# A change to a kernel

A Trainium2 kernel in Tile. Each change is traced through the code before it is run; then its result is given, and at the end why.

## The inputs

From the reference program:

~~~python
D_MODEL = 1024
BATCH = 1
SEQ = 128
DEPTH = 1
DEC_BATCH = 1
DEC_SEQ = 512
PAST_LEN = 128
GRID_W = 64
N_HEADS = 8
HEAD_DIM = 64
V_DIM = 2 * HEAD_DIM
D_ATTN = N_HEADS * 2 * HEAD_DIM
N_POOL_GROUPS = 4
POOL_WINDOWS = (2, 4, 8, 16)
D_POOL = D_MODEL // 2
POOL_GROUP_DIM = D_POOL // N_POOL_GROUPS
D_FF = 2816
CONV_W = 3
ROPE_BASE = 10000.0
Q_BLOCK = 128
EPS = 1e-6
D_IN = D_POOL + 3 * D_ATTN + 2 * D_MODEL
kernel_name = "hybrid_pool_diffattn_prefix_dit_step"
_drawn_inputs = setup_inputs
def setup_inputs(seed: int = 0) -> dict:
    key = jax.random.key(seed)
    ks = jax.random.split(key, 26)
    nrm = jax.random.normal
    f32 = jnp.float32
    return {
        "x_prompt": nrm(ks[0], (BATCH, SEQ, D_MODEL), f32),
        "x_sample": nrm(ks[1], (DEC_BATCH, DEC_SEQ, D_MODEL), f32),
        "cache_k": nrm(ks[2], (DEC_BATCH, DEPTH, PAST_LEN, N_HEADS, 2, HEAD_DIM), f32),
        "cache_v": nrm(ks[3], (DEC_BATCH, DEPTH, PAST_LEN, N_HEADS, V_DIM), f32),
        "c": nrm(ks[4], (DEC_BATCH, D_MODEL), f32),
        "c_ctx": nrm(ks[5], (D_MODEL,), f32),
        "w_ada": nrm(ks[6], (DEPTH, D_MODEL, 6 * D_MODEL), f32) * D_MODEL ** -0.5,
        "b_ada": nrm(ks[7], (DEPTH, 6 * D_MODEL), f32) * 0.01,
        "w_in": nrm(ks[8], (DEPTH, D_MODEL, D_IN), f32) * D_MODEL ** -0.5,
        "w_pool": nrm(ks[9], (DEPTH, N_POOL_GROUPS, POOL_GROUP_DIM, POOL_GROUP_DIM), f32) * POOL_GROUP_DIM ** -0.5,
        "pool_scale": 1.0 + 0.1 * nrm(ks[10], (DEPTH, D_POOL), f32),
        "w_proj_a": nrm(ks[11], (DEPTH, D_POOL, D_MODEL), f32) * D_POOL ** -0.5,
        "w_proj_b": nrm(ks[12], (DEPTH, D_ATTN, D_MODEL), f32) * D_ATTN ** -0.5,
        "w_out": nrm(ks[13], (DEPTH, D_MODEL, D_MODEL), f32) * D_MODEL ** -0.5,
        "lam_q1": nrm(ks[14], (DEPTH, HEAD_DIM), f32) * 0.1,
        "lam_k1": nrm(ks[15], (DEPTH, HEAD_DIM), f32) * 0.1,
        "lam_q2": nrm(ks[16], (DEPTH, HEAD_DIM), f32) * 0.1,
        "lam_k2": nrm(ks[17], (DEPTH, HEAD_DIM), f32) * 0.1,
        "subln_w": 1.0 + 0.1 * nrm(ks[18], (DEPTH, V_DIM), f32),
        "norm1_w": 1.0 + 0.1 * nrm(ks[19], (DEPTH, D_MODEL), f32),
        "norm2_w": 1.0 + 0.1 * nrm(ks[20], (DEPTH, D_MODEL), f32),
        "w_ffn_in": nrm(ks[21], (DEPTH, D_MODEL, 2 * D_FF), f32) * D_MODEL ** -0.5,
        "ffn_conv_w": nrm(ks[22], (DEPTH, CONV_W, D_FF), f32) * CONV_W ** -0.5,
        "ffn_conv_b": nrm(ks[23], (DEPTH, D_FF), f32) * 0.01,
        "w_ffn_out": nrm(ks[24], (DEPTH, D_FF, D_MODEL), f32) * D_FF ** -0.5,
        "final_norm_w": 1.0 + 0.1 * nrm(ks[25], (D_MODEL,), f32),
    }
def setup_inputs(seed=0):
    import zlib
    import numpy as np
    out = dict(_drawn_inputs(seed))
    spreads = {}
    factors = {'b_ada': 3.771,
     'lam_q1': 200.0,
     'ffn_conv_b': 8.0,
     'cache_k': 3.519,
     'cache_v': 3.011,
     'lam_q2': 5.131}
    for name, (base, spread) in spreads.items():
        noise = np.random.default_rng([zlib.crc32(name.encode()), seed]).standard_normal(out[name].shape)
        drawn = base * np.exp(spread * noise) if base else spread * noise
        out[name] = __import__('jax').numpy.asarray(drawn.astype(out[name].dtype))
    for name, factor in factors.items():
        out[name] = (out[name] * factor).astype(out[name].dtype)
    return out
~~~

## The kernel

This version passes the check below. Parts that the changes do not touch are left out, as marked.

~~~python
import math
from contextlib import ExitStack
import numpy as np
import concourse.bass as bass
import concourse.tile as tile
from concourse import mybir
from concourse._compat import with_exitstack
from concourse.masks import make_identity
F32 = mybir.dt.float32
F32R = mybir.dt.float32r
AF = mybir.ActivationFunctionType
ALU = mybir.AluOpType
AX = mybir.AxisListType
PSUM = bass.MemoryType.PSUM
P = 128
D = 1024
KD = D // P
LAT = 512
PRO = 128
TOK = LAT + PRO
HALF = TOK // 2
NT = TOK // P
NH = 8
HD = 64
NG = 4
FF = 2816
NF = FF // P
GRID_W = 64
EPS = 1e-6
LAM_INIT = 0.8 - 0.6 * math.exp(-0.3 * 0)
COL_U, COL_Q, COL_K, COL_V, COL_G = 0, 512, 1536, 2560, 3584
V_C, V_CC, V_N1, V_N2, V_PS, V_CW, V_CB, V_SUB, V_END = 0, 8, 16, 24, 32, 36, 102, 124, 125
# ... lines 33 to 52 left out
    pick = np.zeros((40, NH, P), np.float32)
# ... lines 54 to 58 left out
def trunk_kernel(ctx: ExitStack, tc: tile.TileContext, a: dict, o: list):
# ... lines 60 to 69 left out
    w_pa, w_pb, w_out = a["w_proj_a"][0], a["w_proj_b"][0], a["w_out"][0]
    w_fi, w_fo = a["w_ffn_in"][0], a["w_ffn_out"][0]
# ... lines 72 to 74 left out
    def y_rows(t):
        return y_sample[t * P:(t + 1) * P, :] if t < 4 else y_prompt
    const = ctx.enter_context(tc.tile_pool(name="const", bufs=1))
    wpool = ctx.enter_context(tc.tile_pool(name="wpool", bufs=4))
    res = ctx.enter_context(tc.tile_pool(name="res", bufs=1))
# ... lines 80 to 84 left out
        return psS.tile([P, 2, 512], F32, tag="S", name=name)
    def bankP(name):
        return psP.tile([P, 2, 512], F32, tag="P", name=name)
    def bank2(name):
        turn[0] += 1
        return bankP(name) if turn[0] % 3 == 0 else bankS(name)
    def bank1(name):
        return psB.tile([P, 512], F32, tag="B", name=name)
    def f(ap):
        return ap.bitcast(F32)
    def two(ap):
        return ap.rearrange("p (b n) -> p b n", b=2)
    def wload(src, shape, name, eng=nc.vector):
# ... lines 98 to 100 left out
        nc.sync.dma_start(rv.rearrange("p (a b) -> p a b", a=shape[0]), src)
        hi = wpool.tile([P, 1024], F32R, tag="whi", name=f"whi_{name}")
        lo = wpool.tile([P, 1024], F32R, tag="wlo", name=f"wlo_{name}")
        nc.scalar.copy(hi[:, :n], rv)
        eng.tensor_tensor(lo[:, :n], rv, f(hi[:, :n]), ALU.subtract)
        return (hi[:, :n].rearrange("p (a b) -> p a b", a=shape[0]),
                lo[:, :n].rearrange("p (a b) -> p a b", a=shape[0]))
    def wcols(w, c0, ncol, k0, nk, name, eng=nc.vector):
# ... lines 109 to 142 stand in the diff
    vcol = const.tile([P, V_END], F32, tag="vcol", name="vcol")
    sc = const.tile([P, 2, KD], F32, tag="silu", name="silu")
    cst = const.tile([P, KD, 4], F32R, tag="cst", name="cst")
    rcp = const.tile([P, NG, 2, 8], F32, tag="rcp", name="rcp")
    neglam = const.tile([P, 1], F32, tag="neglam", name="neglam")
    sub8 = const.tile([P, 1], F32, tag="sub8", name="sub8")
    modc = {n: const.tile([P, KD, 2], F32, tag=n, name=n) for n in ("sc1", "sh1", "sc2", "sh2")}
    hT = [res.tile([P, KD, TOK], F32R, tag=f"r{i}", name=f"hT{i}") for i in range(2)]
# ... lines 151 to 155 left out
    def put(which, ps, js):
        if which in ("sh1", "sh2"):
            put_shift(modc[which], ps, js)
        else:
            put_scale(modc[which], V_N1 if which == "sc1" else V_N2, ps, js)
    def ada_acc(pool, col, hf, name):
        c0 = col + hf * 512
        acc = pool.tile([P, 2, 512], F32, tag="acc", name=f"acc_{name}{hf}", bufs=2)
        nc.gpsimd.memset(acc, 0.0)
        for c in range(2):
            nc.sync.dma_start(acc[0:1, c, :], b_ada[:, c0:c0 + 512])
        for u in range(4):
            raw = wpool.tile([P, 2, 512], F32, tag="raw", name=f"raw_{name}{hf}{u}", bufs=3)
            nc.sync.dma_start(raw, w_ada[2 * u * P:(2 * u + 2) * P, c0:c0 + 512].rearrange("(k p) n -> p k n", p=P))
            for ki in range(2):
                for c in range(2):
# ... lines 172 to 194 stand in the diff
        nc.vector.reciprocal(r, r)
        return r
    with tc.tile_pool(name="boot", bufs=1, reuse_waits="tile") as boot:
        chunks = [("sh1", 0, 0), ("sc1", D, 0), ("sh1", 0, 1), ("sc1", D, 1)]
        NATIVE = {("sh1", 0): (0, 1, 2, 3)}
        POOLED = {}
        BOOT = "x0 x1 01 x2 01 x3 01 x4 01 11 v 0 11 11 11 1 21"
        vc_ = boot.tile([16, P], F32, tag="vc", name="vc")
        vr = boot.tile([V_END - 16, P], F32, tag="vr", name="vr")
# ... lines 204 to 206 left out
        for t in range(NT):
            xn.append(boot.tile([P, D], F32, tag="xn", name=f"xn{t}", bufs=NT))
# ... lines 209 to 230 left out
            hi = wpool.tile([P, 4, 256], F32R, tag="whi", name=f"whi_qk{i}")
            lo = wpool.tile([P, 4, 256], F32R, tag="wlo", name=f"wlo_qk{i}")
# ... lines 233 to 235 left out
        for which, col, hf in chunks:
            arow[which, hf] = boot.tile([5, 512], F32, tag="rows", name=f"rows_{which}{hf}", bufs=4)
# ... lines 238 to 258 left out
        def x_norm(t):
            junk = boot.tile([P, D], F32, tag="junk", name=f"junk{t}")
            ss = boot.tile([P, 1], F32, tag="ss", name=f"ss{t}", bufs=NT)
            nc.scalar.activation(junk, xn[t], AF.Square, accum_out=ss)
            rr = rstd_of(boot, ss, f"n1_{t}")
            nc.vector.tensor_scalar(xn[t], xn[t], rr, None, ALU.mult)
        def x_turn(t):
            pt = bankS(f"pt{t}")
            for j in range(KD):
                tr(pt[:, j // 4, (j % 4) * P:(j % 4 + 1) * P], xn[t][:, j * P:(j + 1) * P])
# ... lines 269 to 275 stand in the diff
            rows = arow[which, hf]
            ps = bank1(f"ps_{which}{hf}")
            native, pooled = NATIVE.get((which, hf), ()), POOLED.get((which, hf), ())
            parts = {}
            for u in range(4):
                raw = araw[which, hf, u]
                if u in native:
                    parts[u] = ((cck, raw),)
                    continue
                if hf:
                    wh, wl = [boot.tile([P, 2, 512], F32R, tag=t, name=f"{t}_{which}{hf}{u}", bufs=n)
                              for t, n in (("xn", NT), ("araw", 16))]
                else:
                    wh, wl = [wpool.tile([P, 2, 512], F32R, tag=t, name=f"{t}_{which}{hf}{u}") for t in ("whi", "wlo")]
# ... lines 290 to 292 left out
            order = [u for u in range(4) if u not in pooled] + [u for u in pooled]
# ... lines 294 to 312 left out
        def run(gen, n=9):
# ... lines 314 to 318 left out
        pinned[0] = True
# ... lines 320 to 326 left out
        pinned[0] = False
# ... lines 328 to 346 left out
    hp_ = hctx.enter_context(tc.tile_pool(name="hp", bufs=1, reuse_waits="tile", side="right"))
    PADW = 8 + LAT + 16 + PRO + 8
    U = {}
    onecol = hp_.tile([P, 79], F32R, tag="onecol", name="onecol")
    nc.vector.tensor_scalar(onecol, ident[:, 0:1].to_broadcast([P, 79]), 0.0, None, ALU.mult)
    nc.vector.tensor_copy(onecol[:, 39:40], one)
    ssq = hp_.tile([40, HALF], F32, tag="ssq", name="ssq")
# ... lines 354 to 364 stand in the diff
        CK, CV = {}, {}
        def cache_load(kind, i):
            src, dst, n = {"ck": (cache_k, CK, 2), "cv": (cache_v, CV, 1)}[kind]
            dst[i] = att.tile([P, 256], F32, tag=kind, name=f"{kind}{i}", bufs=n)
            nc.sync.dma_start(dst[i], src[:, i * 256:(i + 1) * 256])
        def load_attention():
            nc.sync.dma_start(cos, a["k_cos"])
# ... lines 372 to 386 left out
        def rope(ps, name, scale):
# ... lines 388 to 391 left out
            nc.vector.stream_shuffle(sh, y, SHUF)
            nc.gpsimd.tensor_tensor(y, y, cos, ALU.mult)
            nc.vector.tensor_tensor(sh, sh, sin, ALU.mult)
            nc.vector.tensor_tensor(y, y, sh, ALU.add)
            return y_
        def q_load(h):
# ... lines 398 to 411 stand in the diff
                ps = bank(f"psq{h}")
                yield from proj_steps(ps, w, hT)
            y = rope(ps, f"q{h}", 0.125)
            qd = [att.tile([P, TOK], F32R, tag=f"qd{m}", name=f"qd{m}_{h}") for m in range(2)]
            ql = att.tile([P, TOK], F32R, tag="ql", name=f"ql{h}")
            for r, o, t in MAPS(qd):
                nc.scalar.copy(t[r], y[r])
                nc.vector.tensor_tensor(ql[r], y[r], f(t[r]), ALU.subtract)
                nc.gpsimd.tensor_copy(t[o], f(t[r]))
            Q[h] = qd, ql
        def MAPS(pair):
            lo, hi = slice(0, HD), slice(HD, P)
            return (lo, hi, pair[0]), (hi, lo, pair[1])
        def k_tiles(h):
            K[h] = [hp_.tile([P, KEYS], F32R, tag=f"ks{m}", name=f"ks{m}_{h}", bufs=2) for m in range(2)]
# ... lines 427 to 442 left out
                nk = att.tile([P, P], F32, tag="nk", name=f"nk{h}", bufs=1)
# ... lines 444 to 451 left out
        def k_part(h, ps=None):
            if ps is None:
                w = weights("k", h)
                ps = bankP(f"psk{h}")
                yield from proj_steps(ps, w, hT)
            y = rope(ps, f"k{h}", 1.0)
            k_split(h, y, slice(P, KEYS))
            Y[h] = y
        def v_load(hp):
            return [wcols(w_in, COL_V + hp * 256, 256, 4 * i, 4, f"v{hp}{i}") for i in range(2)]
        def v_part(hp):
            w = weights("v", hp)
            c0 = hp * 256
            vp = [[att.tile([P, n, 256], F32R, tag=f"v{i}{j}", name=f"v{i}{j}_{hp}", bufs=1)
                   for j, n in enumerate((1, 2, 2, 1))] for i in range(2)]
            V[hp] = [[x[0][:, 0, :], x[1][:, 0, :], x[1][:, 1, :], x[2][:, 0, :], x[2][:, 1, :], x[3][:, 0, :]]
                     for x in vp]
            nc.scalar.copy(vp[0][0][:, 0, :], CV[hp])
            nc.vector.tensor_tensor(vp[1][0][:, 0, :], CV[hp], f(vp[0][0][:, 0, :]), ALU.subtract)
            for j, ts in enumerate(((0, 1), (2, 3), (4,))):
                pair = bank1(f"psv{hp}{j}").rearrange("p (t n) -> p t n", t=2)
                for t in ts:
                    for k in range(KD):
                        wh, wl = w[k // 4]
# ... lines 476 to 483 stand in the diff
                    nc.scalar.copy(nv, ps[:, 0, :])
# ... lines 485 to 490 stand in the diff
            mm(out, qd[m][:, q0:q0 + P], k[:, k0:k0 + n], True, False)
            mm(out, ql[r, q0:q0 + P], k[r, k0:k0 + n], False, True)
        def attend(h, t, m):
            name = f"{h}{t}"
            if m == 0:
                Z[h, t] = [att.tile([P, 2], F32, tag=x, name=f"{x}_{name}", bufs=4) for x in ("z", "nm")]
# ... lines 497 to 506 left out
            for i, s, n, bufs in maps:
                nc.vector.tensor_reduce(nm[:, i:i + 1], s, AX.XY, ALU.max, negate=True)
                p = att.tile([P, n], F32, tag=f"p{i}{n}", name=f"p{i}_{name}", bufs=bufs)
                nc.scalar.activation(p.rearrange("p (b n) -> p b n", b=s.shape[1]), s, AF.Exp,
                                     bias=nm[:, i:i + 1], accum_out=z[:, i:i + 1])
# ... lines 512 to 564 left out
        def u_part(g):
            w = weights("u", g)
            ps = bankP(f"psu{g}")
            yield from proj_steps(ps, w, hT)
            u = hp_.tile([P, PADW], F32, tag=("ks0", "ks1", "u2", "u3")[g], name=f"u{g}", bufs=2 if g < 2 else 1)
            nc.gpsimd.memset(u, 0.0)
            nc.scalar.copy(u[:, 8:8 + HALF], ps[:, 0, :HALF])
            nc.scalar.copy(u[:, 8 + HALF:8 + LAT], ps[:, 1, :LAT - HALF])
            nc.scalar.copy(u[:, 24 + LAT:24 + LAT + PRO], ps[:, 1, LAT - HALF:HALF])
            U[g] = u
        def u_pool(g):
# ... lines 576 to 578 left out
            for i in range(g + 1):
                s2 = att.tile([P, PADW], F32, tag="rsh", name=f"s{g}{i}")
                eng.tensor_tensor(s2[:, :n - step], s[:, :n - step], s[:, step:n], ALU.add)
                s, n, step = s2, n - step, step * 2
# ... lines 583 to 595 left out
        Q, K, V, Y, Z, A, TT, PO, SQ = {}, {}, {}, {}, {}, {}, {}, {}, {}
# ... lines 597 to 599 left out
        need += [("u", g) for g in range(NG)]
        loads = {"q": q_load, "k": k_load, "v": v_load, "u": u_load}
        W = {}
        def weights(kind, i):
            n = need.index((kind, i))
            for st in need[n:n + 2]:
# ... lines 606 to 658 stand in the diff
        k_tiles(0)
        between(-1, bankP)
        each(q_part(0, qk0[0]))
# ... lines 662 to 706 stand in the diff
        mrg = mctx.enter_context(tc.tile_pool(name="mrg", bufs=1, reuse_waits="tile"))
        on = [mrg.tile([P, NH, TOK], F32R, tag=f"on{i}", name=f"on{i}") for i in range(2)]
        mix = [mrg.tile([P, NG, TOK], F32R, tag=f"mix{i}", name=f"mix{i}") for i in range(2)]
        tmp = mctx.enter_context(tc.tile_pool(name="mtmp", bufs=4, reuse_waits="tile"))
        G = {}
        def gate_load(j, i):
            return wcols(w_in, COL_G + i * D + j * P, P, 0, KD, f"g{i}{j}")
        def gate_proj(j, i):
            ps = bank2(f"ps_g{i}{j}")
            proj(ps, gate_load(j, i), hT, KD)
            G[j, i] = ps
        def gate_sig(j, i):
            s = tmp.tile([P, TOK], F32, tag="t1", name=f"sg{i}{j}")
            nc.scalar.activation(two(s), G[j, i][:, :, :HALF], AF.Sigmoid)
            return s
        with tc.tile_pool(name="pmix", bufs=1, reuse_waits="tile") as pmx:
            praw = wpool.tile([P, 1024], F32, tag="raw", name="pick_raw", bufs=3)
            nc.sync.dma_start(praw[:40, :], a["k_pick"])
            pick_ = wpool.tile([P, 1024], F32R, tag="whi", name="pick")
            nc.scalar.copy(pick_[:40, :], praw[:40, :])
            pick = pick_[:40, :].rearrange("p (h j) -> p h j", h=NH)
            rh = pmx.tile([40, HALF], F32R, tag="rh", name="rh")
            rl = pmx.tile([40, HALF], F32R, tag="rl", name="rl")
            def head_scales():
                rr = ssq
                nc.scalar.activation(rr, ssq, AF.Sqrt, bias=eps[:40], scale=1.0 / P)
                nc.vector.reciprocal(rr, rr)
                nc.scalar.copy(rh, rr)
                nc.vector.tensor_tensor(rl, rr, f(rh), ALU.subtract)
            def head_norm(h):
                y = pmx.tile([P, TOK], F32, tag="t0", name=f"on32_{h}", bufs=2)
                for b in range(2):
# ... lines 739 to 760 stand in the diff
                    bs = slice(b * HALF, (b + 1) * HALF)
                    pm = bank1(f"pm{g}{b}")[:, :HALF]
                    mm3(pm, wh[:, g, :], wl[:, g, :], ah[:, 0, bs], al[:, 0, bs], True, True)
                    nc.scalar.activation(mix[0][:, g, bs], pm, AF.Copy, scale=ps_)
# ... lines 765 to 824 stand in the diff
        woB = [wo.tile([P, 3, D], F32R, tag=f"woB{i}", name=f"woB{i}") for i in range(2)]
        def wo_of(i, k):
            return woA[i][:, k, :] if k < 5 else woB[i][:, k - 5, :]
        for k in range(KD):
            raw = wpool.tile([P, 1024], F32, tag="raw", name=f"raw_wo{k}", bufs=3)
# ... lines 830 to 858 stand in the diff
                    if j % 2:
# ... lines 860 to 867 stand in the diff
    nc.gpsimd.dma_start(fw, a["final_norm_w"].unsqueeze(0).broadcast_to([P, D]))
    GRP = 11
    def gate2():
# ... lines 871 to 886 stand in the diff
        nc.scalar.copy(two(av), pa[:, :, :HALF])
        nc.scalar.activation(two(cv), pa[:, :, :HALF], AF.Identity, bias=vcol[:, V_CB + i:V_CB + i + 1], scale=w[1])
        for s0, s1 in ((0, LAT), (LAT, TOK)):
            nc.vector.scalar_tensor_tensor(cv[:, s0 + 1:s1], av[:, s0:s1 - 1], w[0], cv[:, s0 + 1:s1],
                                           ALU.mult, ALU.add)
            nc.vector.scalar_tensor_tensor(cv[:, s0:s1 - 1], av[:, s0 + 1:s1], w[2], cv[:, s0:s1 - 1],
                                           ALU.mult, ALU.add)
        nc.scalar.activation(cv, cv, AF.Silu)
# ... lines 895 to 913 stand in the diff
        gB = [ffn.tile([P, GRP - 8, TOK], F32R, tag=f"gB{i}", name=f"gB{g}{i}", bufs=1) for i in range(2)]
        def g_of(i, j):
            return gA[i][:, j, :] if j < 8 else gB[i][:, j - 8, :]
        for j in range(GRP):
            ffn_tile(g * GRP + j, g_of(0, j), g_of(1, j))
            next(later, None)
# ... lines 920 to 928 stand in the diff
            blocks = [[u] for u in units]
            if last:
                blocks = blocks[:-3] + [units[-3:]]
            hs = slice(hf * 512, hf * 512 + 512)
            for blk in blocks:
                w = {}
                for u, n in blk:
                    wh, wl = wcols(w_fo, hf * 512, 512, g * GRP + u, n, f"fo{g}{hf}{u}")
                    for j in range(n):
# ... lines 938 to 953 stand in the diff
_OUTS = [(1, PRO, D), (1, LAT, D), (1, 1, PRO, NH, 2, HD), (1, 1, PRO, NH, P)]
def kernel(**inputs):
    import concourse.bacc as _bacc
    from concourse.bass_utils import run_bass_kernel_spmd as _run
    nc = _bacc.Bacc("TRN2", target_bir_lowering=False, num_devices=1)
    arrays, args = {}, {}
# ... lines 960 to 969 left out
~~~

## The check

Each version is built for the chip and then run in the instruction-level simulator with its race detector on. The run must end, and the outputs must be finite and agree with the reference within bounds. A version can fail by a data race, a semaphore race, a deadlock, NaN or inf, wrong values, a read of memory that it has not written, or a refusal by the build. The simulator fills memory that was never written with NaN and refuses most reads of bytes that still belong to an earlier tile. Tile gives a tile its slot at its first write; tiles of one tag take their slots in the order in which the code first writes them, while other ready work may be reordered; a deadlock over slots is found when the kernel is built.

## Change 1, to the kernel above

~~~diff
--- before.py
+++ after.py
@@ -109,34 +109,42 @@
         src = w[k0 * P:(k0 + nk) * P, c0:c0 + ncol].rearrange("(k p) n -> p k n", p=P)
         return wload(src, (nk, ncol), name, eng)
     pinned = [False]
-    clock = [0.0]
-    def pin(ins, cols):
+    def pin(ins):
         if pinned[0]:
             tc.keep_in_program_order(ins)
-            clock[0] += cols / 2400
     def mm(out, s, m, start, stop):
-        pin(nc.tensor.matmul(out, s, m, start=start, stop=stop), m.shape[-1])
+        pin(nc.tensor.matmul(out, s, m, start=start, stop=stop))
     def tr(out, x):
-        pin(nc.tensor.transpose(out, x, ident), 2 * P)
+        pin(nc.tensor.transpose(out, x, ident))
     def mm3(out, sh, sl, mh, ml, start, stop):
         mm(out, sh, mh, start, False)
         mm(out, sh, ml, False, False)
         mm(out, sl, mh, False, stop)
-    def proj(ps, w, act, nk, c0=0, halves=((0, 1),)):
+    def proj(ps, w, act, nk, c0=0, halves=(0, 1)):
         (wh, wl), (ah, al) = w, act
-        for bs in halves:
-            for k in range(nk):
-                for i, (s, m) in enumerate(((wh, ah), (wh, al), (wl, ah))):
-                    for b in bs:
-                        nc.tensor.matmul(ps[:, b, :HALF], s[:, k, c0:c0 + P],
-                                         m[:, k, b * HALF:(b + 1) * HALF],
-                                         start=k == 0 and i == 0, stop=k == nk - 1 and i == 2)
+        for k in range(nk):
+            for i, (s, m) in enumerate(((wh, ah), (wh, al), (wl, ah))):
+                for b in halves:
+                    mm(ps[:, b, :HALF], s[:, k, c0:c0 + P], m[:, k, b * HALF:(b + 1) * HALF],
+                       k == 0 and i == 0, k == nk - 1 and i == 2)
+    def proj_steps(ps, w, act):
+        (wh, wl), (ah, al) = w, act
+        for k in range(KD):
+            for i, (x, m) in enumerate(((wh, ah), (wh, al), (wl, ah))):
+                for b in range(2):
+                    mm(ps[:, b, :HALF], x[:, k, :], m[:, k, b * HALF:(b + 1) * HALF],
+                       k == 0 and i == 0, k == KD - 1 and i == 2)
+            if k < KD - 1:
+                yield
     ident = const.tile([P, P], F32, tag="ident", name="ident")
     make_identity(nc, ident)
     eps = const.tile([P, 1], F32, tag="eps", name="eps")
     nc.vector.memset(eps, EPS)
     one = const.tile([P, 1], F32, tag="one", name="one")
     nc.vector.memset(one, 1.0)
+    onerow = const.tile([P, 15], F32R, tag="onerow", name="onerow")
+    nc.vector.tensor_scalar(onerow, ident[:, 0:1].to_broadcast([P, 15]), 0.0, None, ALU.mult)
+    nc.vector.tensor_copy(onerow[:, 7:8], one)
     ones = const.tile([P, P], F32R, tag="ones", name="ones")
     nc.vector.tensor_copy(ones, one.to_broadcast([P, P]))
     sel5 = const.tile([5, 2], F32, tag="sel5", name="sel5")
@@ -172,23 +180,38 @@
                     nc.vector.scalar_tensor_tensor(acc[:, c, :], raw[:, ki, :], sc[:, c, 2 * u + ki:2 * u + ki + 1],
                                                    acc[:, c, :], ALU.mult, ALU.add)
             yield acc
-    def acc_cols(acc, which, hf):
-        pc = bank1(f"pc_{which}{hf}")
-        for j in range(4):
-            for c in range(2):
-                nc.tensor.matmul(pc[:, 2 * j + c:2 * j + c + 1], acc[:, c, j * P:(j + 1) * P], one[:, 0:1],
-                                 start=True, stop=True)
-        put(which, pc[:, :8].rearrange("p (j c) -> p j c", c=2), slice(hf * 4, hf * 4 + 4))
-    def acc_bcast(acc, dst, hf, name):
-        hi = wpool.tile([P, 2, 512], F32R, tag="whi", name=f"bh_{name}{hf}")
-        lo = wpool.tile([P, 2, 512], F32R, tag="wlo", name=f"bl_{name}{hf}")
+    def acc_split(acc, name):
+        hi = wpool.tile([P, 2, 512], F32R, tag="whi", name=f"bh_{name}")
+        lo = wpool.tile([P, 2, 512], F32R, tag="wlo", name=f"bl_{name}")
         nc.scalar.copy(hi, acc)
         nc.vector.tensor_tensor(lo, acc, f(hi), ALU.subtract)
+        return hi, lo
+    def acc_rows(acc, i, ps):
+        for n, x in enumerate(acc_split(acc, f"n2{i}")):
+            for c in range(2):
+                r = 2 * i + c
+                mm(ps[:8, :], onerow[:, 7 - r:15 - r], x[:, c, :], i + n + c == 0, i + n + c == 5)
+    def rows_cols(pool, ps):
+        rows = pool.tile([8, 512], F32, tag="n2rows", name="n2rows", bufs=1)
+        nc.vector.tensor_copy(rows, ps[:8, :])
+        yield
+        yield
+        pc = bank1("pc_n2")
+        for j in range(4):
+            pin(nc.tensor.transpose(pc[:, j * 8:(j + 1) * 8], rows[:, j * P:(j + 1) * P], ident[:8, :8]))
+        cols = pc[:, :32].rearrange("p (j w h c) -> p w h j c", w=2, h=2, c=2)
+        for w, which in enumerate(("sh2", "sc2")):
+            for hf in range(2):
+                put(which, cols[:, w, hf], slice(hf * 4, hf * 4 + 4))
+    def acc_bcast(acc, dst, cols, name):
+        hi, lo = acc_split(acc, name)
         for c in range(2):
-            pb = bank1(f"pb_{name}{hf}{c}")
-            nc.tensor.matmul(pb, ones, hi[:, c, :], start=True, stop=False)
-            nc.tensor.matmul(pb, ones, lo[:, c, :], start=False, stop=True)
-            nc.scalar.copy(dst[c][:, hf * 512:(hf + 1) * 512], pb)
+            pb = bank1(f"pb_{name}{c}")
+            mm(pb, ones, hi[:, c, :], True, False)
+            mm(pb, ones, lo[:, c, :], False, True)
+            nc.scalar.copy(dst[c][:, cols], pb)
+            if c == 0:
+                yield
     def rstd_of(pool, ss, name, n=1):
         r = pool.tile([P, n], F32, tag="rstd", name=f"rstd_{name}", bufs=4)
         nc.scalar.activation(r, ss, AF.Sqrt, bias=eps, scale=1.0 / D)
@@ -269,7 +292,7 @@
             nc.scalar.copy(xT[:, :, t * P:(t + 1) * P], pt.rearrange("p b (j n) -> p (b j) n", j=4))
         def vectors():
             pv2 = bank1("pv2")
-            pin(nc.tensor.transpose(pv2[:, :V_END - 16], vr, ident[:V_END - 16, :V_END - 16]), 0)
+            pin(nc.tensor.transpose(pv2[:, :V_END - 16], vr, ident[:V_END - 16, :V_END - 16]))
             nc.vector.tensor_copy(vcol[:, 16:], pv2[:, :V_END - 16])
             nc.vector.tensor_scalar(sub8, vcol[:, V_SUB:V_SUB + 1], 1.0 - LAM_INIT, None, ALU.mult)
         def ada_sum(which, hf):
@@ -354,11 +377,15 @@
     SHUF = [i ^ 16 for i in range(32)]
     KEYS = P + TOK
     PBUFS = 7
-    L_S, L_T, L_P, L_K = 3.0, 3.6, 2.2, 8.0
-    SPAN = 25.0, 30.2, 30.4, 29.0
-    FIRST = "S00 S01 x S10 S11 S20 S21 S30 S31 S40"
-    REST = "S00 S01 x T0 S10 P0 S11 T1 S20 P1 S21 T2 S30 P2 S31 S40"
-    END = "x m0 m1 T0 T1 P0 m2 T2 P1 P2 m3"
+    MIX = "u0 13g n0 1g n1 2g m0 u1 2g n2 2g n3 2g m1 u2 2g n4 1g n5 2g m2 u3 2g n6 2g n7 2g m3 9g"
+    PHASES = (
+        "4b 7p S00 S01 p 3b x b S10 2b S11 S20 4b S21 S30 2b S31 S40 4b",
+        "S00 3p S01 2p x 3p T0 S10 3p P0 S11 T1 3p S20 p P1 S21 p T2 S30 2p P2 S31 p S40 5p",
+        *("S00 3b S01 3p x 2p T0 2p S10 p 2b P0 S11 T1 3b S20 P1 S21 b T2 3b S30 2b P2 S31 2b S40 4b",
+          "S00 3p S01 2p x 2p T0 p S10 p P0 S11 p T1 2p S20 2p P1 S21 T2 2p S30 P2 S31 2p S40 6p") * 2,
+        "S00 3b S01 3p x 2p T0 2p S10 p 2b P0 S11 T1 3b S20 P1 S21 b T2 3b S30 2b P2 S31 2b S40 4b",
+        "S00 3p S01 2p x 2p T0 p S10 p P0 S11 T1 3p S20 p P1 S21 p T2 2p S30 P2 S31 p S40 2p",
+        "p x m0 m1 p T0 3p T1 P0 m2 T2 2p P1 p P2 5p m3")
     with tc.tile_pool(name="att", bufs=2, reuse_waits="tile") as att:
         cos = hp_.tile([P, LAT], F32, tag="u2", name="cos")
         sin = hp_.tile([P, LAT], F32, tag="u3", name="sin")
@@ -398,14 +425,6 @@
             return wcols(w_in, COL_Q + h * P, P, 0, KD, f"q{h}", nc.gpsimd)
         def k_load(h):
             return wcols(w_in, COL_K + h * P, P, 0, KD, f"k{h}", nc.gpsimd)
-        def proj_steps(ps, w, act):
-            (wh, wl), (ah, al) = w, act
-            for k in range(KD):
-                for i, (x, m) in enumerate(((wh, ah), (wh, al), (wl, ah))):
-                    for b in range(2):
-                        mm(ps[:, b, :HALF], x[:, k, :], m[:, k, b * HALF:(b + 1) * HALF],
-                           k == 0 and i == 0, k == KD - 1 and i == 2)
-                yield
         def q_part(h, ps=None, bank=bankP):
             if ps is None:
                 w = weights("q", h)
@@ -476,8 +495,8 @@
                         hh = hT[0][:, k, t * P:(t + 1) * P]
                         hl = hT[1][:, k, t * P:(t + 1) * P]
                         mm3(pair[:, t % 2, :], hh, hl, wh[:, k % 4, :], wl[:, k % 4, :], k == 0, k == KD - 1)
-                        if k % 2:
-                            yield t in (1, 3) and k == KD - 1
+                        if k % 2 and (t, k) != (ts[-1], KD - 1):
+                            yield
                 ps, vh, vl = pair[:, :len(ts), :], vp[0][j + 1], vp[1][j + 1]
                 if j == 2:
                     nv = att.tile([P, 256], F32, tag="nk", name=f"nv{hp}", bufs=1)
@@ -485,6 +504,8 @@
                     nc.gpsimd.dma_start(ncv[:, c0:c0 + 256], nv)
                 nc.scalar.copy(vh, ps)
                 nc.vector.tensor_tensor(vl, ps, f(vh), ALU.subtract)
+                if j < 2:
+                    yield True
         def scores(out, h, m, q0, k0, n):
             qd, ql = Q[h]
             r, _, k = MAPS(K[h])[m]
@@ -606,53 +627,29 @@
                 if st not in W:
                     W[st] = loads[st[0]](st[1])
             return W[kind, i]
-        fillers, done, free = {"P": [], "B": []}, [0], {}
-        def fill(which="PB"):
-            for b in which:
-                if not fillers[b] or clock[0] < free.get(b, 0):
-                    continue
-                end = next(fillers[b][0], fillers)
-                if end is fillers:
-                    fillers[b].pop(0)
-                if end:
-                    free[b] = clock[0] + L_P
-                if end is fillers:
-                    return fill(which)
-                done[0] += 1
-                return True
-            return False
-        def await_(t):
-            while clock[0] < t:
-                if not fill():
-                    clock[0] += 0.1
         def each(gen):
             for _ in gen:
                 pass
-        slots = [0.0, 0.0]
+        queue = {"p": [], "b": []}
+        def project(b, n):
+            while n:
+                gen = queue[b][0]
+                if next(gen, gen) is gen:
+                    queue[b].pop(0)
+                n -= 1
         def step(h, op):
-            kind, i = op[0], int(op[1:] or 0)
-            if kind in "ST":
-                await_(slots.pop(0))
-            if kind == "S":
-                if i == 0:
-                    await_(free.get(("K", h), 0))
+            kind, i = op[0], int(op[1:] or 0) if op[0] in "STPm" else 0
+            if op[-1] in queue:
+                project(op[-1], int(op[:-1] or 1))
+            elif kind == "S":
                 attend(h, i // 10, i % 10)
-                slots.append(clock[0] + L_S)
             elif kind == "T":
                 turned(h - 1, i)
-                slots.append(clock[0] + L_T)
-                free["T", i] = clock[0] + L_T
             elif kind == "P":
-                await_(free["T", i])
                 values(h - 1, i)
             elif kind == "x":
-                await_(slots.pop(0))
                 between(h)
-                slots.append(clock[0] + L_T)
-            elif kind == "m":
-                while i not in U:
-                    if not fill("P"):
-                        clock[0] += 0.1
+            else:
                 u_pool(i)
         weights("q", 1)
         load_attention()
@@ -662,45 +659,23 @@
         each(k_part(0, qk0[1]))
         each(q_part(1, None, bankS))
         pinned[0] = True
-        def k_timed(h):
-            yield from k_part(h)
-            free["K", h] = clock[0] + L_K
-        def finish(which):
-            while fillers[which]:
-                if not fill(which):
-                    clock[0] += 0.1
         def line_up(h):
             if h == NH - 1:
-                fillers["P"] += [u_part(g) for g in range(NG)]
-                return 32
+                queue["p"] += [u_part(g) for g in range(NG)]
+                return
             k_tiles(h + 1)
             if h < NH - 2:
                 cache_load("cv" if h % 2 else "ck", h // 2 + 1)
-            fillers["P"].append(k_timed(h + 1))
-            if h % 2:
-                fillers["P"] = [q_part(h + 1)] + fillers["P"] + ([q_part(h + 2)] if h + 2 < NH else [])
-                return 24
-            fillers["B"].append(v_part(h // 2))
-            return 28
-        clock[0] = 0.0
-        free["P"], free["K", 0] = 2.0, L_K
-        for h in range(NH):
-            span = SPAN[0 if h == 0 else 3 if h == NH - 1 else 2 - h % 2]
-            line_up(h)
-            ops = (REST if h else FIRST).split()
-            count = sum(op[0] != "P" for op in ops)
-            start, n = clock[0], 0
-            for op in ops:
+            if h % 2 == 0:
+                queue["p"].append(k_part(h + 1))
+                queue["b"].append(v_part(h // 2))
+            else:
+                queue["p"] += [q_part(h + 1), k_part(h + 1)] + ([q_part(h + 2)] if h + 2 < NH else [])
+        for h, ops in enumerate(PHASES):
+            if h < NH:
+                line_up(h)
+            for op in ops.split():
                 step(h, op)
-                n += op[0] != "P"
-                while clock[0] < start + span * n / count and fill():
-                    pass
-            if h < NH - 1:
-                finish("P")
-                finish("B")
-        for op in END.split():
-            step(NH, op)
-        finish("P")
         pinned[0] = False
         between(NH + 1)
     with ExitStack() as mctx:
@@ -739,22 +714,20 @@
                     bs = slice(b * HALF, (b + 1) * HALF)
                     pr = bank1(f"pr{h}{b}")
                     for i, s in enumerate((rh, rl)):
-                        nc.tensor.matmul(pr[:, :HALF], pick[32 * b:32 * b + NH, h, :], s[32 * b:32 * b + NH, :],
-                                         start=i == 0, stop=i == 1)
+                        mm(pr[:, :HALF], pick[32 * b:32 * b + NH, h, :], s[32 * b:32 * b + NH, :], i == 0, i == 1)
                     nc.vector.scalar_tensor_tensor(y[:, bs], oraw[:, h, bs], sub8, pr[:, :HALF],
                                                    ALU.mult, ALU.mult)
                 nc.scalar.copy(on[0][:, h, :], y)
-                nc.vector.tensor_tensor(on[1][:, h, :], y, f(on[0][:, h, :]), ALU.subtract)
+                (nc.gpsimd if h % 2 else nc.vector).tensor_tensor(on[1][:, h, :], y, f(on[0][:, h, :]), ALU.subtract)
             def u_split(g):
                 ph = pmx.tile([P, 1, TOK], F32R, tag="t5", name=f"ph{g}", bufs=1)
                 pl = pmx.tile([P, 1, TOK], F32R, tag="t6", name=f"plo{g}", bufs=1)
                 for o0, n, base in ((0, LAT, 8), (LAT, PRO, 24 + LAT)):
                     uv = U[g][:, base:base + n]
                     nc.scalar.copy(ph[:, 0, o0:o0 + n], uv)
-                    nc.vector.tensor_tensor(pl[:, 0, o0:o0 + n], uv, f(ph[:, 0, o0:o0 + n]), ALU.subtract)
+                    nc.gpsimd.tensor_tensor(pl[:, 0, o0:o0 + n], uv, f(ph[:, 0, o0:o0 + n]), ALU.subtract)
                 U[g] = ph, pl
             def u_mix(g):
-                u_split(g)
                 (wh, wl), (ah, al) = wp, U[g]
                 ps_ = vcol[:, V_PS + g:V_PS + g + 1]
                 for b in range(2):
@@ -765,60 +738,99 @@
                     nc.vector.scalar_tensor_tensor(mix[1][:, g, bs], pm, ps_, f(mix[0][:, g, bs]),
                                                    ALU.mult, ALU.subtract)
             wp = wload(w_pool.rearrange("g c e -> c g e"), (NG, P), "wp")
+            def gates():
+                for j in range(2):
+                    for i in range(2):
+                        ps = bank2(f"ps_g{i}{j}")
+                        yield from proj_steps(ps, gate_load(j, i), hT)
+                        G[j, i] = ps
+                        sig[j, i] = gate_sig(j, i)
+                        yield
+            sig = {}
             head_scales()
-            for g in range(NG):
-                u_mix(g)
-                for h in range(2 * g, 2 * g + 2):
-                    head_norm(h)
-            sig = {}
-            for j, i in ((0, 0), (0, 1), (1, 0)):
-                gate_proj(j, i)
-            for j, i in ((0, 0), (0, 1)):
-                sig[j, i] = gate_sig(j, i)
+            gate = gates()
+            pinned[0] = True
+            for op in MIX.split():
+                if op[-1] == "g":
+                    for _ in range(int(op[:-1])):
+                        next(gate, None)
+                elif op[0] == "u":
+                    u_split(int(op[1]))
+                elif op[0] == "m":
+                    u_mix(int(op[1]))
+                else:
+                    head_norm(int(op[1]))
+            pinned[0] = False
         hctx.close()
         res2 = ctx.enter_context(tc.tile_pool(name="res2", bufs=1, reuse_waits="tile", side="right"))
         actx = ExitStack()
         accp = actx.enter_context(tc.tile_pool(name="accp", bufs=2, reuse_waits="tile", side="right"))
         mg = [(res, res2)[i].tile([P, KD, TOK], F32R, tag=f"r{2 + i}", name=f"mg{i}") for i in range(2)]
         def ada_later():
+            ps = None
             for which, col in (("sh2", 3 * D), ("sc2", 4 * D), ("g1", 2 * D)):
                 for hf in range(2):
                     for acc in ada_acc(accp, col, hf, which):
                         yield
                     if which == "g1":
-                        g1acc.append(acc)
+                        yield from acc_bcast(acc, [acc[:, c, :] for c in range(2)], slice(0, 512), f"g1{hf}")
+                        g1.append(acc)
                     else:
-                        acc_cols(acc, which, hf)
-        g1acc = []
+                        if ps is None:
+                            ps = bank1("ps_n2")
+                        acc_rows(acc, 2 * (which == "sc2") + hf, ps)
+                if which == "sc2":
+                    yield from rows_cols(accp, ps)
+        g1 = []
         later = ada_later()
         wpa = None
+        pinned[0] = True
         for j in range(KD):
+            def more(n):
+                for _ in range(n if j else 0):
+                    next(later, None)
             ga, gb = sig[j, 0], sig[j, 1]
+            wpb = wcols(w_pb, j * P, P, 0, KD, f"pb{j}")
+            pb = bank2(f"psyb{j}")
+            proj(pb, wpb, on, KD)
+            nc.vector.tensor_tensor(two(gb), two(gb), pb[:, :, :HALF], ALU.mult)
+            more(1)
             if j % 2 == 0:
                 wpa = wcols(w_pa, j * P, 256, 0, NG, f"pa{j}")
             pa = bank2(f"psya{j}")
             proj(pa, wpa, mix, NG, c0=(j % 2) * P)
             nc.vector.tensor_tensor(two(ga), two(ga), pa[:, :, :HALF], ALU.mult)
-            wpb = wcols(w_pb, j * P, P, 0, KD, f"pb{j}")
-            pb = bank2(f"psyb{j}")
-            proj(pb, wpb, on, KD)
-            if j + 1 < KD:
-                gate_proj(j + 1, 1)
-                sig[j + 1, 0], sig[j + 1, 1] = gate_sig(j + 1, 0), gate_sig(j + 1, 1)
+            more(1)
             if j + 2 < KD:
                 gate_proj(j + 2, 0)
-            nc.vector.tensor_tensor(two(gb), two(gb), pb[:, :, :HALF], ALU.mult)
+                more(1)
+                gate_proj(j + 2, 1)
             nc.vector.tensor_tensor(ga, ga, gb, ALU.add)
             nc.scalar.copy(mg[0][:, j, :], ga)
             nc.vector.tensor_tensor(mg[1][:, j, :], ga, f(mg[0][:, j, :]), ALU.subtract)
-            for _ in range(3 if j < KD - 1 else 4):
-                next(later, None)
+            if j + 2 < KD:
+                sig[j + 2, 0], sig[j + 2, 1] = gate_sig(j + 2, 0), gate_sig(j + 2, 1)
+                more(2)
     h2 = mg
     tail = ctx.enter_context(tc.tile_pool(name="tail", bufs=1, reuse_waits="tile"))
     x2 = [tail.tile([P, D], F32, tag=f"x2_{t}", name=f"x2_{t}") for t in range(NT)]
     g2 = [tail.tile([P, D], F32, tag=f"g2_{c}", name=f"g2_{c}") for c in range(2)]
+    def ffn_half(i, u):
+        w = wcols(w_fi, u * FF + i * P, P, 0, KD, f"f{'au'[u]}{i}")
+        ps = bank2(f"pf{'au'[u]}{i}")
+        proj(ps, w, h2, KD, halves=(0,))
+        return ps, w
+    def ffn_proj(i, u):
+        if (i, u) in early or i < 2:
+            ps, w = early.get((i, u)) or ffn_half(i, u)
+            proj(ps, w, h2, KD, halves=(1,))
+            return ps
+        w = wcols(w_fi, u * FF + i * P, P, 0, KD, f"f{'au'[u]}{i}")
+        ps = bank2(f"pf{'au'[u]}{i}")
+        proj(ps, w, h2, KD)
+        return ps
+    early = {}
     with tc.tile_pool(name="wo", bufs=1, reuse_waits="tile") as wo:
-        g1 = [wo.tile([P, D], F32, tag=f"g1_{c}", name=f"g1_{c}") for c in range(2)]
         for t in range(NT):
             nc.sync.dma_start(x2[t], x_rows(t))
         woA = [res.tile([P, 5, D], F32R, tag=f"r{i}", name=f"woA{i}") for i in range(2)]
@@ -830,29 +842,32 @@
             nc.sync.dma_start(raw, w_out[k * P:(k + 1) * P, :])
             nc.scalar.copy(wo_of(0, k), raw)
             nc.vector.tensor_tensor(wo_of(1, k), raw, f(wo_of(0, k)), ALU.subtract)
-        for hf in range(2):
-            acc_bcast(g1acc[hf], g1, hf, "g1")
-        for t in range(NT):
-            c = 0 if t < 4 else 1
+        Y2 = {}
+        def out_steps(t):
             ts = slice(t * P, (t + 1) * P)
             ps = bank2(f"pso{t}")
             for k in range(KD):
                 for i, (s, m) in enumerate(((0, 0), (0, 1), (1, 0))):
                     for b in range(2):
-                        nc.tensor.matmul(ps[:, b, :], mg[s][:, k, ts], wo_of(m, k)[:, b * 512:(b + 1) * 512],
-                                         start=k == 0 and i == 0, stop=k == KD - 1 and i == 2)
-            y = wo.tile([P, D], F32, tag="y", name=f"y{t}", bufs=2)
-            nc.vector.tensor_tensor(two(y), ps, two(g1[c]), ALU.mult)
+                        mm(ps[:, b, :], mg[s][:, k, ts], wo_of(m, k)[:, b * 512:(b + 1) * 512],
+                           k == 0 and i == 0, k == KD - 1 and i == 2)
+                if k % 2 and k < KD - 1:
+                    yield
+            y = Y2[t] = wo.tile([P, D], F32, tag="y", name=f"y{t}", bufs=2)
+            for b in range(2):
+                nc.vector.tensor_tensor(y[:, b * 512:(b + 1) * 512], ps[:, b, :], g1[b][:, t // 4, :], ALU.mult)
             nc.vector.tensor_tensor(x2[t], x2[t], y, ALU.add)
             ss = wo.tile([P, 1], F32, tag="ss", name=f"ss2_{t}", bufs=4)
             nc.scalar.activation(y, x2[t], AF.Square, accum_out=ss)
             r = rstd_of(wo, ss, f"n2_{t}")
             nc.vector.tensor_scalar(y, x2[t], r, None, ALU.mult)
+        def modulate(t):
+            c, ts, y = t // 4, slice(t * P, (t + 1) * P), Y2[t]
             h32 = wo.tile([P, KD, P], F32, tag="h32", name=f"h32_{t}", bufs=1)
             for q in range(2):
                 pt = bank1(f"pt2_{t}{q}")
                 for j in range(4):
-                    nc.tensor.transpose(pt[:, j * P:(j + 1) * P], y[:, (4 * q + j) * P:(4 * q + j + 1) * P], ident)
+                    tr(pt[:, j * P:(j + 1) * P], y[:, (4 * q + j) * P:(4 * q + j + 1) * P])
                 for j in range(4):
                     kk = 4 * q + j
                     src, s_, b_ = pt[:, j * P:(j + 1) * P], modc["sc2"][:, kk, c:c + 1], modc["sh2"][:, kk, c:c + 1]
@@ -860,8 +875,26 @@
                         nc.scalar.activation(h32[:, kk, :], src, AF.Identity, bias=b_, scale=s_)
                     else:
                         nc.vector.tensor_scalar(h32[:, kk, :], src, s_, b_, ALU.mult, ALU.add)
-            nc.scalar.copy(h2[0][:, :, ts], h32)
-            nc.vector.tensor_tensor(h2[1][:, :, ts], h32, f(h2[0][:, :, ts]), ALU.subtract)
+            n = KD if t < NT - 1 else KD // 2
+            for k in range(0, KD, n):
+                ks = slice(k, k + n)
+                nc.scalar.copy(h2[0][:, ks, ts], h32[:, ks, :])
+                nc.vector.tensor_tensor(h2[1][:, ks, ts], h32[:, ks, :], f(h2[0][:, ks, ts]), ALU.subtract)
+        pinned[0] = True
+        first = [out_steps(t) for t in range(2)]
+        for n in (2, 9):
+            for g in first:
+                for _ in range(n):
+                    next(g, None)
+        for t in range(2, NT):
+            for n, _ in enumerate(out_steps(t)):
+                if n == 2 or t == 2 and n == 1:
+                    modulate(t - 1 if n == 2 else 0)
+        for n, (i, u) in enumerate(((0, 0), (0, 1), (1, 0))):
+            if n == 2:
+                modulate(NT - 1)
+            early[i, u] = ffn_half(i, u)
+        pinned[0] = False
     actx.close()
     ffn = ctx.enter_context(tc.tile_pool(name="ffn", bufs=2, reuse_waits="tile"))
     fw = ffn.tile([P, D], F32, tag="fw", name="fw", bufs=1)
@@ -871,16 +904,10 @@
         for hf in range(2):
             for acc in ada_acc(ffn, 5 * D, hf, "g2"):
                 yield
-            acc_bcast(acc, g2, hf, "g2")
+            yield from acc_bcast(acc, g2, slice(hf * 512, hf * 512 + 512), f"g2{hf}")
         yield
     def ffn_tile(i, gh, gl):
-        wa = wcols(w_fi, i * P, P, 0, KD, f"fa{i}")
-        pa = bank2(f"pfa{i}")
-        order = ((0,), (1,)) if i < 2 else ((0, 1),)
-        proj(pa, wa, h2, KD, halves=order)
-        wu = wcols(w_fi, FF + i * P, P, 0, KD, f"fu{i}")
-        pu = bank2(f"pfu{i}")
-        proj(pu, wu, h2, KD, halves=order)
+        pa, pu = (ffn_proj(i, u) for u in range(2))
         av = ffn.tile([P, TOK], F32, tag="av", name=f"av{i}", bufs=1)
         cv = ffn.tile([P, TOK], F32, tag="cv", name=f"cv{i}")
         w = [vcol[:, V_CW + j * NF + i:V_CW + j * NF + i + 1] for j in range(3)]
@@ -895,19 +922,30 @@
         nc.vector.tensor_tensor(two(cv), two(cv), pu[:, :, :HALF], ALU.mult)
         nc.scalar.copy(gh, cv)
         nc.vector.tensor_tensor(gl, cv, f(gh), ALU.subtract)
-    sqs = ffn.tile([P, NT, 2], F32, tag="sqs", name="sqs", bufs=1)
-    def square(t, hf):
-        hs = slice(hf * 512, hf * 512 + 512)
-        y = ffn.tile([P, 512], F32, tag="yr", name=f"sq3_{t}{hf}")
-        nc.scalar.activation(y, x2[t][:, hs], AF.Square, accum_out=sqs[:, t, hf:hf + 1])
-    def finish(t):
-        ss = ffn.tile([P, 1], F32, tag="ss", name=f"ss3_{t}", bufs=4)
-        nc.vector.tensor_tensor(ss, sqs[:, t, 0:1], sqs[:, t, 1:2], ALU.add)
-        r = rstd_of(ffn, ss, f"n3_{t}")
-        for hf in range(2):
-            hs = slice(hf * 512, hf * 512 + 512)
-            nc.vector.scalar_tensor_tensor(x2[t][:, hs], x2[t][:, hs], r, fw[:, hs], ALU.mult, ALU.mult)
-            nc.sync.dma_start(y_rows(t)[:, hs], x2[t][:, hs])
+    sqs = ffn.tile([P, NT, 4], F32, tag="sqs", name="sqs", bufs=1)
+    def finish(t, pieces):
+        zs, c0 = [], 512
+        for n, ps in enumerate(pieces):
+            cs = slice(c0, c0 + ps.shape[-1])
+            c0 = cs.stop
+            y = ffn.tile([P, 512], F32, tag="yr", name=f"yr11{t}{n}")[:, :ps.shape[-1]]
+            nc.vector.tensor_tensor(y, ps, g2[t // 4][:, cs], ALU.mult)
+            nc.vector.tensor_tensor(x2[t][:, cs], x2[t][:, cs], y, ALU.add)
+            nc.scalar.activation(ps, x2[t][:, cs], AF.Square, accum_out=sqs[:, t, 1 + n:2 + n])
+            nc.vector.tensor_tensor(y, x2[t][:, cs], fw[:, cs], ALU.mult)
+            zs.append((y, cs))
+            if n < len(pieces) - 1:
+                nc.vector.tensor_tensor(sqs[:, t, 0:1], sqs[:, t, 0:1], sqs[:, t, 1 + n:2 + n], ALU.add)
+        n = len(pieces)
+        nc.vector.tensor_scalar(sqs[:, t, 0:1], sqs[:, t, 0:1], 1.0 / D, EPS, ALU.mult, ALU.add)
+        r = ffn.tile([P, 1], F32, tag="rstd", name=f"rstd_n3_{t}", bufs=4)
+        nc.scalar.activation(r, sqs[:, t, n:n + 1], AF.Sqrt, bias=sqs[:, t, 0:1], scale=1.0 / D)
+        nc.vector.reciprocal(r, r)
+        for y, cs in zs:
+            nc.vector.tensor_scalar(x2[t][:, cs], y, r, None, ALU.mult)
+        nc.sync.dma_start(y_rows(t)[:, 512:], x2[t][:, 512:])
+        nc.scalar.activation(x2[t][:, :512], x2[t][:, :512], AF.Copy, scale=r)
+        nc.scalar.dma_start(y_rows(t)[:, :512], x2[t][:, :512])
     later = gate2()
     for g in range(NF // GRP):
         gA = [res.tile([P, 8, TOK], F32R, tag=f"r{i}", name=f"gA{g}{i}") for i in range(2)]
@@ -920,9 +958,11 @@
         for hf in range(2):
             last = g == 1 and hf == 1
             pair = [bank2(f"acc{g}{hf}{i}") for i in range(2)]
-            acc = [pair[t // 2][:, t % 2, :] for t in range(4)] + [bank1(f"acc{g}{hf}4")]
+            acc = [pair[t // 2][:, t % 2, :] for t in range(4)] + ([] if last else [bank1(f"acc{g}{hf}4")])
+            acc = [[x] for x in acc]
             if last:
-                acc[3] = bank1(f"acc{g}{hf}3")
+                acc[3] = [bank1(f"acc{g}{hf}3")]
+                acc.append([bank1(f"acc{g}{hf}40")[:, :256], bank2(f"acc{g}{hf}41")[:, 0, :256]])
             units = [(u, min(2, GRP - u)) for u in range(0, GRP, 2)]
             if last:
                 units = [(0, 1)] + [(u, 2) for u in range(1, GRP, 2)]
@@ -938,16 +978,22 @@
                         w[u + j] = wh[:, j, :], wl[:, j, :]
                 for t in range(NT):
                     ts = slice(t * P, (t + 1) * P)
-                    for j, (wh, wl) in w.items():
-                        mm3(acc[t], g_of(0, j)[:, ts], g_of(1, j)[:, ts], wh, wl, j == 0, j == GRP - 1)
+                    for b, ps in enumerate(acc[t]):
+                        n = ps.shape[-1]
+                        for j, (wh, wl) in w.items():
+                            mm3(ps, g_of(0, j)[:, ts], g_of(1, j)[:, ts], wh[:, b * n:(b + 1) * n],
+                                wl[:, b * n:(b + 1) * n], j == 0, j == GRP - 1)
             for t in range(NT):
+                if last:
+                    finish(t, acc[t])
+                    continue
                 y = ffn.tile([P, 512], F32, tag="yr", name=f"yr{g}{hf}{t}")
-                nc.vector.tensor_tensor(y, acc[t], g2[0 if t < 4 else 1][:, hs], ALU.mult)
+                nc.vector.tensor_tensor(y, acc[t][0], g2[t // 4][:, hs], ALU.mult)
                 nc.vector.tensor_tensor(x2[t][:, hs], x2[t][:, hs], y, ALU.add)
                 if g == 1:
-                    square(t, hf)
-                if last:
-                    finish(t)
+                    y = ffn.tile([P, 512], F32, tag="yr", name=f"sq3_{t}")
+                    nc.scalar.activation(y, x2[t][:, hs], AF.Square, accum_out=sqs[:, t, 0:1])
+                    nc.gpsimd.tensor_tensor(x2[t][:, hs], x2[t][:, hs], fw[:, hs], ALU.mult)
 _INS = ["x_prompt", "x_sample", "cache_k", "cache_v", "c", "c_ctx", "w_ada", "b_ada", "w_in", "w_pool",
         "pool_scale", "w_proj_a", "w_proj_b", "w_out", "lam_q1", "lam_k1", "lam_q2", "lam_k2", "subln_w",
         "norm1_w", "norm2_w", "w_ffn_in", "ffn_conv_w", "ffn_conv_b", "w_ffn_out", "final_norm_w"]
~~~

### Trace

1. Hunks in order.
 - Helpers: `pin` loses its clock, `proj` takes flat `halves` through `mm`, `proj_steps` is hoisted and yields only for `k < KD - 1`; new const `onerow` [P,15].
 - Ada: `acc_split`, `acc_rows`, `rows_cols` (banks `ps_n2`, `pc_n2`; tile `n2rows`), `acc_bcast` as a generator.
 - Attention: clocked fillers become `PHASES` strings over queues p and b; the yields of `v_part` move.
 - Mix: `MIX` interleaves gates; two subtractions go to GpSimd.
 - Merge loop: pb before pa, gates two ahead, `more`.
 - Out projection: `out_steps`/`modulate`, `g1` held in accp tiles, `early` FFN halves.
 - End: `finish` over PSUM pieces, `sqs` [P,NT,4], the t=4 accumulator split into two 256-column pieces.

2. Can `project` index an empty queue? It counts the terminating `next`. `k_part`, `q_part` and `u_part` take 7 yields + 1 = 8. `v_part`: j=0 gives 7+1, j=1 gives 7+1, j=2 gives 3, so 19 yields, 20 calls.
 - Phase 0: p 7+1=8; b 4+3+1+2+4+2+4=20.
 - Phase 1: p 3+2+3+3+3+1+1+2+1+5=24 for three parts.
 - Phases 2, 4, 6: p 3+2+2+1=8; b 3+2+3+1+3+2+2+4=20.
 - Phases 3, 5: p 3+2+2+1+1+1+2+2+2+2+6=24.
 - Phase 7: 3+2+2+1+1+3+1+1+2+1+2=19; the last string has 1+1+3+2+1+5=13; 19+13=32 for four `u_part`.
 Every count is exact, and there are 1+1+4+1+1+1=9 strings for h=0..8.

3. Are `U[g]` ready at `m`? m0 and m1 come after 20 calls (16 needed), m2 after 24 (24 needed), m3 after 32. All are present.

4. Slots in the pinned attention. `qd` has 2 buffers (the pool's default); phase 1 writes Q[3] while Q[1] and Q[2] live. The write follows the 24th p, which is in `5p` after `S40`, the last use of Q[1]. In phase 3 it is in `6p`, also after `S40`.

5. `v` tiles have `bufs=1`, and phase 2 runs `v_part(1)` beside `values(1, ·)`, which reads V[0]. Can the bank1 slots jam? Before P1 the b count is 3+2+3=8, so only the j=0 pair is complete and waiting to be evacuated; j=1 starts after P1. At P2 the count is 14, inside j=1. The body of `values` is left out, so which V tiles each P reads is not visible. The printed order never has two v pairs open before P1. The S/T/P/x order equals the former `FIRST`, `REST` and `END`, so the probability-tile order is unchanged.

6. Mix. Gate calls total 13+1+2+2+2+2+2+1+2+2+2+2+9=42; four gates need 32 (7+1 each), so `sig[0..1, 0..1]` exist. These fill the four `t1` slots. `u1` follows `m0`, so `ph`/`pl` with `bufs=1` are released. `pick` and `wp` hold two of the four `whi` slots. Slots come from a free pool, so gate loads use the other two. The GpSimd subtractions touch SBUF only; the GPSIMD page of the Trainium skill forbids PSUM, and `y`, `uv`, `ph`, `on` are not PSUM.

7. Merge loop slots. At even j `wpa` stays live into j+1 while two gates, perhaps one `acc_split`, and `wpb` are loaded. With j=2: `wpa`, g(4,0), g(4,1), the split at call 9, `wpb(3)`: five tiles for four slots before `wpa` is released. Is that a cycle? g(4,0)'s matmuls precede the split in pinned order, so its slot is free for `wpb(3)`; only a strict ring would block. The scheduler draws from a free pool, and step 6 needs the same, so this remains the place to watch.
 Four bank2 tiles per j over three slots: the fourth reuses pb's kind, and `gb` reads pb before it. `sig[j+2, ·]` needs two `t1` slots, freed by the add and the `mg` writes just above it.

8. Does `later` finish? Yields: 16 ada, 2 in `rows_cols`, then 4+1+4+1=10: 28, so 29 calls are needed for the final `g1.append`. `more` gives 5 for each j=1..5 and 2 for j=6 and 7: 25+4=29. Exact; `g1` has two entries in two `acc` slots.

9. `acc_rows`: the one sits at column 7, slice `7 - r:15 - r` places it at output row r. r=2i+c, with i=2w+hf, matches `"p (j w h c)"`. Start occurs only at i=n=c=0 and stop at 3+1+1=5. The first matmul covers all eight rows and 512 columns, so later ones accumulate, as the PSUM page says for set bits. `ps_n2` and `pc_n2` use the two B banks; g1's broadcast comes later. `acc_bcast` overwrites `acc` only after hi and lo have read it.

10. Space in the merge, bytes per partition: on 40960, mix 20480, t1 10240, hT 40960, mg 40960, accp 8192+2048=10240, wpool 12288+16384+16384=45056, const about 2464. Sum 211360. The limit by the SBUF page is about 208 KiB = 212992. The previous out-projection stage adds up to 61440 (r0 to r2) + 20480 + 8192 + 28672 + wo 45312 + 45056 + 2400 = 211552, and it built. The new stage is smaller; the new out-projection stage loses 8192 and gains about 2 KiB.

11. Out projection. `out_steps` yields three times. `modulate(0)` and `modulate(1)` run inside `out_steps(2)`, before `Y2[2]` needs a third `y` slot; then 2 in t=3, 3 in t=4, 4 at the end. `h2` overwrites `mg` only on tile t's tokens, after `out_steps(t)` read them. The `early` halves read tokens 0..319, tiles 0 to 2, modulated by then. They hold three bank2 and three `whi` slots; (1,1) takes the fourth `whi`, and a bank freed by `ffn_tile(0)`. The second half starts in its own bank, so no partial sum is cleared.

12. `gate2`: 4+1+4+1+1=11 yields, and g=0 makes 11 calls; the eleventh performs the last broadcast copy, so `g2` is whole before use.

13. `finish`. `sqs[:, t, 0:1]` is written at g=1, hf=0. One piece: Sqrt(sqs1/D + sqs0/D + EPS). Two pieces: sqs0 absorbs sqs1, then sqs2 enters. The first half takes `fw` on GpSimd after its Square and `r` at the end; the second takes both through `y`. t=4 keeps two `yr` tiles, matching `bufs=2`. Square's fp32 write into `ps` is a legal ScalarE PSUM write. Last stage: three bank2 and two bank1, exactly eight banks.

14. Counts, names and arithmetic all close. The riskiest new access is the pinned loads over four `whi` slots, closed by g(4,0)'s `proj` standing before the split. What remains is unseen bodies such as `values` and `between`. The forecast is a pass.

Verdict before the run: it passes the check (chance of passing: 81 in 100).

### Result

The version passed the check.

## Why change 1 passed

A near version deadlocked:

~~~text
DeadlockException: Deadlock detected!
Tile sq3_42_10267 (needed by I-10268, InstActivation from kernel.py::928) is waiting for a slot of tag 'yr' of pool 'ffn' (bufs=2); all of that tag's slots are held by yr1140_10257, yr1141_10264.
If the tiles on a line above must be live at the same time, raise bufs= for their tag or give some of them another tag.
  line 1015, in kernel: with tile.TileContext(nc, schedule_with_timeline_sim=True) as tc:
~~~

From that version to this one:

~~~diff
--- before.py
+++ after.py
@@ -924,7 +924,4 @@
         nc.vector.tensor_tensor(gl, cv, f(gh), ALU.subtract)
     sqs = ffn.tile([P, NT, 4], F32, tag="sqs", name="sqs", bufs=1)
-    def square(t, cs, n):
-        y = ffn.tile([P, 512], F32, tag="yr", name=f"sq3_{t}{n}")
-        nc.scalar.activation(y[:, :cs.stop - cs.start], x2[t][:, cs], AF.Square, accum_out=sqs[:, t, n:n + 1])
     def finish(t, pieces):
         zs, c0 = [], 512
@@ -935,5 +932,5 @@
             nc.vector.tensor_tensor(y, ps, g2[t // 4][:, cs], ALU.mult)
             nc.vector.tensor_tensor(x2[t][:, cs], x2[t][:, cs], y, ALU.add)
-            square(t, cs, 1 + n)
+            nc.scalar.activation(ps, x2[t][:, cs], AF.Square, accum_out=sqs[:, t, 1 + n:2 + n])
             nc.vector.tensor_tensor(y, x2[t][:, cs], fw[:, cs], ALU.mult)
             zs.append((y, cs))
@@ -966,6 +963,5 @@
             if last:
                 acc[3] = [bank1(f"acc{g}{hf}3")]
-                end = bank2(f"acc{g}{hf}4")
-                acc.append([end[:, b, :256] for b in range(2)])
+                acc.append([bank1(f"acc{g}{hf}40")[:, :256], bank2(f"acc{g}{hf}41")[:, 0, :256]])
             units = [(u, min(2, GRP - u)) for u in range(0, GRP, 2)]
             if last:
@@ -996,5 +992,6 @@
                 nc.vector.tensor_tensor(x2[t][:, hs], x2[t][:, hs], y, ALU.add)
                 if g == 1:
-                    square(t, hs, 0)
+                    y = ffn.tile([P, 512], F32, tag="yr", name=f"sq3_{t}")
+                    nc.scalar.activation(y, x2[t][:, hs], AF.Square, accum_out=sqs[:, t, 0:1])
                     nc.gpsimd.tensor_tensor(x2[t][:, hs], x2[t][:, hs], fw[:, hs], ALU.mult)
 _INS = ["x_prompt", "x_sample", "cache_k", "cache_v", "c", "c_ctx", "w_ada", "b_ada", "w_in", "w_pool",
~~~

The tightest place is `finish(4, ...)`, the only call with two pieces. Each piece's `y` comes from tag `yr`, which has `bufs=2`. Both are appended to `zs` and read again after `r`, which needs the squared sums of both pieces, so both slots stay held until then. Once the second piece's `y` holds its slot, nothing else in that loop may take a `yr` slot. The line that secures this is `nc.scalar.activation(ps, x2[t][:, cs], AF.Square, ...)`: the scratch result goes into the PSUM accumulator that the first multiply has already read, and the PSUM page lets ScalarE write fp32 there.

The near version called `square(t, cs, 1 + n)`, which took its own `yr` tile. With one piece, two tiles fit. For t=4, n=0 the scratch `sq3_41` was freed; at n=1 `yr1140` and `yr1141` held both slots and `sq3_42` needed a third. Neither could be released, since their last reads wait, through `r`, for that Square's sum. The message names exactly these three tiles. The rule, tiles of one tag live together must not exceed `bufs`, comes from the message. The accumulator lines also differ, but the message does not involve them; their separate effect is not run.

On a chip. No chip run of this version is shown, and a pass in the simulator leaves that open.

The trace in hindsight. The forecast was right. Step 13 decided it: it put the Square's output in `ps` and counted "t=4 keeps two `yr` tiles, matching `bufs=2`". It did not say that one more scratch tile would deadlock, and step 14 named the `whi` loads as riskiest instead. The recounts agree: 20 calls for `v_part`, 24 for three projections, 19+13=32 for `u_part`, 42 gate calls against 32 needed, 29 `later` calls, 11 for `gate2`, 211360 bytes. Step 5 rested on the left-out body of `values`; the bank totals in steps 7, 9 and 13 rested on left-out PSUM pool lines. The pass settles, for the build and simulator, the doubt of step 7 over five `whi` tiles and that of step 5.

To carry over. When a loop starts keeping its tiles for a read after the loop, count the kept tiles plus every scratch tile of the same tag against `bufs`, on the trip with the most pieces.
